# A change to a kernel

A Trainium2 kernel in Tile. Each change is traced through the code before it is run; then its result is given, and at the end why.

## The inputs

From the reference program:

~~~python
D_MODEL = 1024
BATCH = 1
SEQ = 1024
DEPTH = 2
N_MIXERS = 2
HEAD_DIM = 64
ATTN_HEADS = D_MODEL // HEAD_DIM
ATTN_WIDTH = ATTN_HEADS * HEAD_DIM
DILATED_GROUPS = ((128, 1), (512, 4), (2048, 16))
N_GROUPS_A = len(DILATED_GROUPS)
ATTN_IN_COLS = 3 * N_GROUPS_A * ATTN_WIDTH + ATTN_WIDTH
REL_BUCKETS = 32
REL_MAX_DIST = 2048
SSM_WIDTH = D_MODEL
SSM_GROUP = 16
SSM_N_GROUPS = SSM_WIDTH // SSM_GROUP
SSM_STATE = 64
N_ATTN_LAYERS = (DEPTH + 1) // 2
N_SSM_LAYERS = DEPTH // 2
EPS = 1e-6
NEG = -1e30
kernel_name = "hybrid_dilated_attn_s5_interleaved"
_drawn_inputs = setup_inputs
def setup_inputs(seed: int = 0) -> dict:
    key = jax.random.key(seed)
    ks = jax.random.split(key, 24)
    nrm = jax.random.normal
    f = jnp.float32
    NA, NS, D = N_ATTN_LAYERS, N_SSM_LAYERS, D_MODEL
    G, P, C, E = SSM_N_GROUPS, SSM_STATE, SSM_GROUP, SSM_WIDTH
    x = nrm(ks[0], (BATCH, SEQ, D), f)
    rel_bias = 0.5 * nrm(ks[1], (REL_BUCKETS, ATTN_HEADS), f)
    attn_pre_norm = 1.0 + 0.05 * nrm(ks[2], (NA, D), f)
    attn_w_in = nrm(ks[3], (NA, D, ATTN_IN_COLS), f) * D ** -0.5
    attn_w_out = nrm(ks[4], (NA, ATTN_WIDTH, D), f) * ATTN_WIDTH ** -0.5
    attn_post_norm = 1.0 + 0.05 * nrm(ks[5], (NA, D), f)
    ssm_pre_norm = 1.0 + 0.05 * nrm(ks[6], (NS, D), f)
    ssm_w_in = nrm(ks[7], (NS, D, 2 * E), f) * D ** -0.5
    ssm_a_re = -0.5 + 0.01 * nrm(ks[8], (NS, G, P), f)
    ssm_a_im = math.pi * jnp.arange(P, dtype=f)[None, None, :] + 0.01 * nrm(ks[9], (NS, G, P), f)
    ssm_log_dt = jax.random.uniform(ks[10], (NS, G), f, math.log(1e-3), math.log(1e-1))
    ssm_b_re = nrm(ks[11], (NS, G, P, C), f) * (2 * C) ** -0.5
    ssm_b_im = nrm(ks[12], (NS, G, P, C), f) * (2 * C) ** -0.5
    ssm_c_re = nrm(ks[13], (NS, G, C, P), f) * (2 * P) ** -0.5
    ssm_c_im = nrm(ks[14], (NS, G, C, P), f) * (2 * P) ** -0.5
    ssm_d = nrm(ks[15], (NS, E), f)
    ssm_w_glu = nrm(ks[16], (NS, E, E), f) * E ** -0.5
    ssm_b_glu = 0.02 * nrm(ks[17], (NS, E), f)
    ssm_w_out = nrm(ks[18], (NS, E, D), f) * E ** -0.5
    ssm_post_norm = 1.0 + 0.05 * nrm(ks[19], (NS, D), f)
    return {"x": x, "rel_bias": rel_bias,
            "attn_pre_norm": attn_pre_norm, "attn_w_in": attn_w_in,
            "attn_w_out": attn_w_out, "attn_post_norm": attn_post_norm,
            "ssm_pre_norm": ssm_pre_norm, "ssm_w_in": ssm_w_in,
            "ssm_a_re": ssm_a_re, "ssm_a_im": ssm_a_im, "ssm_log_dt": ssm_log_dt,
            "ssm_b_re": ssm_b_re, "ssm_b_im": ssm_b_im,
            "ssm_c_re": ssm_c_re, "ssm_c_im": ssm_c_im, "ssm_d": ssm_d,
            "ssm_w_glu": ssm_w_glu, "ssm_b_glu": ssm_b_glu,
            "ssm_w_out": ssm_w_out, "ssm_post_norm": ssm_post_norm}
def setup_inputs(seed=0):
    import zlib
    import numpy as np
    out = dict(_drawn_inputs(seed))
    spreads = {}
    factors = {'ssm_a_re': 200.0,
     'ssm_b_glu': 8.0,
     'ssm_a_im': 34.56,
     'ssm_log_dt': 37.744,
     'ssm_b_re': 48.256,
     'ssm_b_im': 48.016,
     'ssm_c_re': 47.824,
     'ssm_c_im': 48.304}
    for name, (base, spread) in spreads.items():
        noise = np.random.default_rng([zlib.crc32(name.encode()), seed]).standard_normal(out[name].shape)
        drawn = base * np.exp(spread * noise) if base else spread * noise
        out[name] = __import__('jax').numpy.asarray(drawn.astype(out[name].dtype))
    for name, factor in factors.items():
        out[name] = (out[name] * factor).astype(out[name].dtype)
    return out
~~~

## The kernel

This version passes the check below. Parts that the changes do not touch are left out, as marked.

~~~python
import math
from contextlib import ExitStack
import numpy as np
import concourse.bass as bass
import concourse.tile as tile
from concourse import mybir
F32 = mybir.dt.float32
F32R = mybir.dt.float32r
I32 = mybir.dt.int32
AF = mybir.ActivationFunctionType
ALU = mybir.AluOpType
PSUM = bass.MemoryType.PSUM
# ... lines 13 to 40 left out
    def slot(self, name, dt=F32, tag=None):
# ... lines 42 to 61 left out
def split(c, hi, lo, src, scale=None, engine=None):
    nc = c.nc
    if scale is None:
# ... lines 65 to 72 left out
        raw = c.wraw.tile([P, KT * P], F32, tag="wraw", name="wraw")
# ... lines 74 to 96 left out
class Behind:
    def __init__(self, c):
        self.c, self.last = c, None
    def __call__(self, make):
        if self.last is None:
# ... lines 102 to 172 left out
def load_bias(c, p, g):
    t = c.attn.tile([P, 2, 256], F32, tag="T", name="T", bufs=1)
    at = 0 if g < 2 else P
# ... lines 176 to 180 left out
    at = (S - t0) // ORD[g] - n
# ... lines 182 to 185 left out
    at = t0 // ORD[g]
# ... lines 187 to 205 left out
        at = i % 4 * P
# ... lines 207 to 220 left out
class Quads:
    def __init__(self, c):
# ... lines 223 to 252 left out
        self.sums = [t2[:, 0:2], t2[:, 2:4], t3[:, 0:2]]
# ... lines 254 to 258 left out
    def quad(self, raw, order, product, banks, use):
# ... lines 260 to 266 left out
        def weights(i):
# ... lines 268 to 286 left out
        for i in order:
            w = weights(i)
            if accs[ACC[i]] is None:
                accs[ACC[i]] = banks(ACC[i])
            acc = accs[ACC[i]]
            product(i, self.rows[i], w, acc)
# ... lines 293 to 295 left out
            with c.tc.high_priority(AHEAD):
                for b, ps in enumerate(acc):
                    p1, u2, u3 = (self.at(s, b) for s in self.sums)
# ... lines 299 to 312 left out
    def values(self, a, ch):
# ... lines 314 to 323 left out
        def product(i, r, w, acc):
# ... lines 325 to 335 left out
        self.at = lambda s, b: s[:, b]
        self.quad(quarters, [0, 1, 5, 6, 4, 3, 2], product, banks, use)
# ... lines 338 to 359 left out
    scr = c.wraw.tile([P, D], F32, tag="wraw", name="scr")
# ... lines 361 to 376 left out
        O.append(c.outs.tile([P, S], F32, tag="O", name=f"O{g}", bufs=4))
    return O[g]
class Unit:
# ... lines 380 to 390 left out
                t = c.wraw.tile([P, KT * P], F32, tag="wraw", name="wraw")
# ... lines 392 to 394 left out
    def weights(self, i):
        c = self.c
        b11, b21, b12, b22 = self.b11, self.b21, self.b12, self.b22
        one, two = c.nc.vector, c.nc.vector if self.first else c.nc.gpsimd
        if i == 5:
            one.tensor_tensor(b12, b22, b12, op=ALU.subtract)
            one.tensor_tensor(b11, b12, b11, op=ALU.add)
        src = {0: b11, 1: b21, 5: b11, 6: b12, 4: b11, 3: b21, 2: b22}[i]
        w = self.w[i] = c.wsp.tile([P, 2, H], F32R, tag="w", name="wqk")
        c.last_lo = split(c, w[:, 0], w[:, 1], src, engine=two).ins
        if i == 5:
            two.tensor_tensor(b21, b21, b11, op=ALU.subtract)
            two.tensor_tensor(b11, b22, b11, op=ALU.subtract)
    def product(self, i):
# ... lines 409 to 419 left out
    def sums(self, i):
# ... lines 421 to 441 left out
    def qk(self, i):
        c, g = self.c, self.g
        if i == 1:
            self.q, self.k = ([c.attn.tile([P, S], F32R, tag=x + y, name=x + y, bufs=1) for y in "hl"] for x in "qk")
# ... lines 446 to 454 left out
    def load_v(self, n):
        c, p, g = self.c, self.p, self.g
        vp = self.vp = c.attn.tile([P, 4, P], F32, tag="vp", name="vp", bufs=1)
# ... lines 458 to 460 left out
        for dst, at, step in parts:
            src = bass.AP(c.v_dr.tensor, off + at * H, [[o * H, P], [step * H, dst.shape[1]], [1, P]])
# ... lines 463 to 465 left out
    def split_v(self, n):
        c, vp = self.c, self.vp
# ... lines 468 to 488 left out
        parts, at = [], 0
# ... lines 490 to 509 left out
    def exps(self, u, x):
# ... lines 511 to 527 left out
    def split_weights(self, u, x):
# ... lines 529 to 544 left out
    def T(self, u, x):
# ... lines 546 to 550 left out
    def PV(self, u, x):
        c, nc = self.c, self.c.nc
        weights, vs = self.ph.pop((u, x)), self.v
        if self.g == 2:
            hi, lo = weights[0]
# ... lines 556 to 558 left out
        else:
            po = c.pso.tile([P, H], F32, tag="pso", name="pso")
            jobs = []
            for bank, ws in zip(self.banks(u), weights):
# ... lines 563 to 571 left out
    def store(self, u, x):
# ... lines 573 to 590 left out
    pt = c.pst.tile([P, H], F32, tag="pst", name="ptm")
    nc.tensor.transpose(pt[0:32, 0:P], ms, c.ident)
    mt = c.small.tile([32, P], F32, tag="mt", name="mt", bufs=1)
    src = pt[0:32, 0:P][:, ::-1]
    dr = c.ms_dr
    off = dr.offset + (c.pair * 3 + g) * 4096
    if g == 2:
        nc.scalar.copy(mt, src)
        nc.sync.dma_start(bass.AP(dr.tensor, off, [[P, 32], [1, P]]), mt)
        return
    if g == 0:
        md, sv, dims = mt.rearrange("p (i n) -> p i n", i=8), src.rearrange("p (n i) -> p i n", i=8), [[16, 8], [P, 8], [1, 16]]
    else:
        md, sv, dims = mt.rearrange("p (b n) -> p b n", b=2), src.rearrange("p (n b) -> p b n", b=2), [[64, 8], [512, 2], [1, 64]]
    nc.scalar.copy(md, sv)
    for n in range(4):
        nc.sync.dma_start(bass.AP(dr.tensor, off + n * 1024, dims), md[8 * n:8 * n + 8])
def merge_load(c, p):
    cm, e, d = c.compact
    src = bass.AP(c.ms_dr.tensor, c.ms_dr.offset + p * 3 * 4096, [[32, 64], [2048, 6], [1, 32]])
    c.nc.sync.dma_start(cm.rearrange("p g m n -> p (g m) n"), src)
def merge_maxima(c):
    nc = c.nc
    cm, e, d = c.compact
    m, s = cm[:, :, 0], cm[:, :, 1]
    mx, den = d[:, 0], d[:, 1]
    nc.vector.tensor_tensor(mx, m[:, 0], m[:, 1], op=ALU.max)
    nc.vector.tensor_tensor(mx, mx, m[:, 2], op=ALU.max)
    nc.vector.tensor_tensor(e, m, mx.unsqueeze(1).to_broadcast([64, 3, 32]), op=ALU.subtract)
    nc.scalar.activation(e, e, AF.Exp)
def merge_weights(c, p):
    nc = c.nc
    cm, e, d = c.compact
    s, den = cm[:, :, 1], d[:, 1]
    nc.vector.tensor_tensor(s, s, e, op=ALU.mult)
    nc.vector.tensor_tensor(den, s[:, 0], s[:, 1], op=ALU.add)
    nc.vector.tensor_tensor(den, den, s[:, 2], op=ALU.add)
    nc.vector.reciprocal(den, den)
    nc.vector.scalar_tensor_tensor(e, e, 0.5, den.unsqueeze(1).to_broadcast([64, 3, 32]), op0=ALU.mult, op1=ALU.mult)
    off = c.wt_dr.offset + p * 3 * 2048
    nc.sync.dma_start(bass.AP(c.wt_dr.tensor, off, [[32, 64], [2048, 3], [1, 32]]), e)
def weights_of(c, p, g):
    if g:
        w = c.wraw.tile([P, S], F32, tag="wraw", name="mw")
    else:
        w = c.outs.tile([P, S], F32, tag="O", name="mw", bufs=4)
    off = c.wt_dr.offset + (p * 3 + g) * 2048
    for h in range(2):
        c.nc.sync.dma_start(w[HEADS[h]], bass.AP(c.wt_dr.tensor, off + h * S, [[0, 64], [1, S]]))
    return w
class Program:
    def __init__(self, c):
        self.c, self.last = c, {}
    def __call__(self, job, *args):
        instructions = self.c.nc.cur_bb.bb.instructions
        before = len(instructions)
        with ExitStack() as es:
            for i in self.last.values():
                es.enter_context(self.c.tc.issue_after(i))
            job(*args)
        for i in self.c.nc.cur_bb.bb.instructions[before:]:
            if i.engine in IN_ORDER:
                self.last[i.engine] = i
def attn_units(c, w_in):
    nc, tc = c.nc, c.tc
    units = [Unit(c, m) for m in range(24)]
    c.outputs = [[] for _ in range(8)]
    step = Program(c)
    units[0].load(w_in)
    for i in (0, 1, 5):
        units[0].weights(i)
    for m in range(26):
        cur = units[m] if m < 24 else None
        one = units[m - 1] if 1 <= m < 25 else None
        two = units[m - 2] if m >= 2 else None
        nxt = units[m + 1] if m + 1 < 24 else None
        def run(*steps):
            for unit, name, *args in steps:
                if unit is not None:
                    step(getattr(unit, name), *args)
        if one and one.g == 0:
            extra = rotations(c, one.p)
        elif two and c.merge is not None:
            if two.g == 0:
                step(merge_weights, c, c.merge)
            extra = merge(c, c.merge, c.outputs[c.merge], two.g)
            if two.g == 1:
                c.merge = None
        else:
            extra = iter(())
# ... lines 681 to 692 stand in the diff
            c.pair = two.p
# ... lines 694 to 704 stand in the diff
            merge_load(c, two.p)
            if two.p < 7:
                step(merge_maxima, c)
                c.merge = two.p
            else:
                c.last = c.outputs[7]
def merge(c, p, O, part):
    nc = c.nc
    halves = [slice(n * H, n * H + H) for n in range(2)]
    for g in ((2, 0), (1,))[part]:
        for n, cols in enumerate(halves):
            w = c.slot("mw", tag="b")
            off = c.wt_dr.offset + (p * 3 + g) * 2048 + n * H
            for h in range(2):
                nc.sync.dma_start(w[HEADS[h]], bass.AP(c.wt_dr.tensor, off + h * S, [[0, 64], [1, H]]))
            nc.gpsimd.tensor_tensor(O[g][:, cols], O[g][:, cols], w, op=ALU.mult)
            yield
    for cols in halves:
        nc.gpsimd.tensor_tensor(O[2][:, cols], O[2][:, cols], O[part][:, cols], op=ALU.add)
        yield
    if part == 0:
        return
    if p >= EARLY:
        for cols in halves:
            w = c.slot("mg", tag="b")
            nc.sync.dma_start(w, c.g_dr[p, :, cols])
            nc.gpsimd.tensor_tensor(O[2][:, cols], O[2][:, cols], w, op=ALU.mult)
            yield
    nc.sync.dma_start(c.on_dr[p], O[2])
def merge_last(c, O, w):
    nc = c.nc
    for g in range(3):
        nc.vector.tensor_tensor(O[g], O[g], w[g], op=ALU.mult)
        if g:
            nc.gpsimd.tensor_tensor(O[g], O[g], O[g - 1], op=ALU.add)
    g7 = c.wraw.tile([P, S], F32, tag="wraw", name="mg")
    nc.sync.dma_start(g7, c.g_dr[7])
    nc.vector.tensor_tensor(O[2], O[2], g7, op=ALU.mult)
    return O[2]
def row_tile(pool, th, kh, part):
    return pool.tile([P, 4, H], F32R, tag=f"a{th}{kh}{part}", name=f"h{part}{th}{kh}")
def attention(c, a):
    nc, tc = c.nc, c.tc
    c.h = h = []
    c.w_engine = nc.vector
    c.merge = c.compact = None
    with tc.tile_pool(name="vphase", bufs=1, side="right", reuse_waits="tile") as pool:
        for th in range(2):
            h.append([Halves(*(row_tile(pool if th > kh else c.pa, th, kh, x) for kh in range(2))) for x in "hl"])
        c.vslot = lambda n, dt: (pool if n in (2, 3, 10, 11) else c.pf).tile([P, 4, H], dt, tag=f"v{n}", name=f"v{n}")
        tabs = pool.tile([P, 11, 2, 32], F32, tag="tabs", name="tabs")
        pairs = [(tabs[:, k, 0, :], tabs[:, k, 1, :]) for k in range(11)]
        c.apow, c.bfac, c.rot = pairs[0:3], pairs[3], pairs[4:11]
        c.vextra = pool.tile([P, 256], F32, tag="extra", name="extra")
        src = a["attn_pre_norm"]
        gs = c.vslot(10, F32).rearrange("p (a b) x -> p a (b x)", a=2)
        gain, sq = gs[:, 0], gs[:, 1]
        xs = [x.rearrange("p (a b) x -> p a (b x)", a=2)[:, n] for x in (c.vslot(k, F32) for k in (8, 9, 6, 7)) for n in range(2)]
        def load_x(i):
            c.last_x = nc.sync.dma_start(xs[i], a["x"][i * P:(i + 1) * P, :]).ins
        load_x(0)
        grow, ones = [c.slot("grow", tag="b")[0:1] for _ in range(2)], c.slot("ones", tag="a")[0:1, 0:P]
        for n, t in enumerate(grow):
            nc.sync.dma_start(t, bass.AP(src.tensor, src.offset + n * H, [[0, 1], [1, H]]))
        zeros, idle = c.slot("zeros", F32R, tag="a"), c.psl.tile([P, H], F32, tag="psl", name="idle")
        nc.vector.memset(f32(zeros), 0.0)
        def wait(n):
            for _ in range(n):
                nc.tensor.matmul(idle, zeros[:, 0:P], zeros, start=True, stop=True)
        wait(IDLE)
        nc.vector.memset(ones, 1.0)
        ident = c.slot("ident")[:, 0:P]
        nc.sync.dma_start(ident, a["ident"])
        c.raw_first = [x[:, 2 * n:2 * n + 2] for x in (c.vslot(4, F32), c.vslot(5, F32)) for n in range(2)]
        for n in range(4):
            if n == 2:
                load_x(1)
            nc.sync.dma_start(c.raw_first[n], a["w_v"][0, n])
        load_x(2)
        nc.vector.tensor_copy(c.identr, ident)
        pgs = [c.pst.tile([P, H], F32, tag="pst", name="pg") for _ in range(2)]
        for ps, t in zip(pgs, grow):
            last = nc.tensor.matmul(ps, ones, t, start=True, stop=True)
        with tc.issue_after(last.ins):
            wait(IDLE)
        def rows(i, splits=None):
# ... lines 791 to 798 left out
    c.attn = c.es_attn.enter_context(tc.tile_pool(name="attn", bufs=1, side="right", reuse_waits="tile"))
    attn_units(c, a["w_in"])
    return h
def in_order(c, srcs, h, use, after=None, start=None, ws=()):
    t = 0
    def one(e, th, ps):
# ... lines 805 to 810 left out
    if start == "block":
        jobs = [(e, th) + ((c.psj, "psj"), (c.psl, "psl"))[th] for th in range(2) for e in range(2)]
        pss = [pool.tile([P, H], F32, tag=tag, name="psb") for _, _, pool, tag in jobs]
        for ks in (range(KT - 2), range(KT - 2, KT)):
            for ps, (e, th, _, _) in zip(pss, jobs):
                proj_part(c, ps, ws[e], h[th], ks)
                if ks[0]:
                    one(e, th, ps)
    elif start == "half":
        for e in range(2):
            one(e, 0, proj_half(c, ws[e], h[0]))
        pss = [c.psj.tile([P, H], F32, tag="psj", name="psj") for _ in range(2)]
        for part in range(2):
            cs = slice(part * 256, part * 256 + 256)
            for e in range(2):
                proj_part(c, pss[e][:, cs], ws[e], [x[:, :, cs] for x in h[1]], range(KT), part == 0)
                if part:
                    one(e, 1, pss[e])
    c.wide = int(start == "half")
    pairs = 2 if start == "half" else 0
    for e in range(len(ws), len(srcs) - pairs):
        w = load_w(c, srcs[e])
        for th in range(2):
            one(e, th, proj_half(c, w, h[th]))
# ... lines 835 to 837 left out
    for th in range(2):
        for e, w in ws:
            one(e, th, proj_half(c, w, h[th]))
# ... lines 841 to 846 left out
def attn_gate(c, a, h):
# ... lines 848 to 877 left out
    weights = []
    def step(t):
        if t < 7 - EARLY:
            early(EARLY + t)
        if t == 1:
            with c.tc.issue_after(c.last_hi), c.tc.issue_after(c.early_lo):
                merge_maxima(c)
                merge_weights(c, 7)
        c.wide = int(t >= 3)
        if t == 2 * EARLY - 2:
            with c.tc.high_priority(AHEAD):
                weights.extend(weights_of(c, 7, g) for g in range(3))
    ws = {}
    for t, (p, th) in enumerate(((0, 0), (0, 1), (1, 0), (1, 1), (2, 0), (3, 0), (2, 1), (3, 1))):
# ... lines 892 to 894 left out
        step(t)
    c.wide = c.banks = 0
    merged = merge_last(c, c.last, weights)
# ... lines 898 to 960 left out
        x = c.wraw.tile([P, D], F32, tag="wraw", name="xr")
# ... lines 962 to 974 left out
    t = c.outs.tile([P, D], F32, tag="O", name="post", bufs=4)
# ... lines 976 to 1006 left out
class Vec:
    def __init__(self, c, scr):
        self.nc, self.scr, self.at = c.nc, scr, 0
# ... lines 1010 to 1016 left out
    def ts(self, out, a, s1, op0, s2=None, op1=None):
        if s2 is None:
# ... lines 1019 to 1029 left out
        at = self.at
# ... lines 1031 to 1048 left out
        self.at = at
    def sincos(self, sn, cs, x, n):
        A, M = ALU.add, ALU.mult
        at = self.at
# ... lines 1053 to 1089 left out
        self.at = at
# ... lines 1091 to 1143 left out
class Prep:
    def __init__(self, c, a, v):
        nc = c.nc
        self.c, self.a = c, a
        O = []
# ... lines 1149 to 1193 left out
                self.raw[et + k] = t[:, 256 * k:256 * k + 256].rearrange("p (r k s x) -> p r k s x", r=2, k=4, s=2)
        self.made = {}
    def powers(self, et):
        c, nc = self.c, self.c.nc
        ps = slice(et * 4, et * 4 + 4)
        raw = self.raw[et]
        ca = outers(c, [c.wraw.tile([P, D], F32, tag="wraw", name=f"ca{n}") for n in range(2)], self.tmp,
                    [y[:, ps] for y in self.cp], [raw[:, n, :, 1] for n in range(2)], True)
        for n in range(2):
            for s in range(2):
                dst = bass.AP(c.ca_dr.tensor, c.ca_dr.offset + (et * 2 + n) * 64 * 1152 + s * 144, [[1152, 64], [288, 4], [1, 144]])
                nc.sync.dma_start(dst, ca[n][HEADS[s]])
        z = outers(c, [c.slot(x, tag="b") for x in ("zr", "zi")], self.tmp, [y[:, ps] for y in self.bp], [raw[:, n, :, 0] for n in range(2)])
        for n in range(2):
            for s in range(2):
                nc.vector.tensor_copy(self.bd[HEADS[s], n, :, 16 * s:16 * s + 16], z[n][HEADS[s], :, 0:16])
        self.made[et] = ca, z
    def products(self, et):
        c, nc = self.c, self.c.nc
        ps = slice(et * 4, et * 4 + 4)
        ca, z = self.made.pop(et)
        pk = c.pst.tile([P, H], F32, tag="pst", name="pk")
        with c.tc.high_priority(AHEAD):
            for n in range(2):
                for k in range(4):
                    nc.tensor.matmul(pk[32 * k:32 * k + 32, 0:P], self.bd[:, n, k, :], ca[n][:, k, 0:128],
                                     start=n == 0, stop=n == 1, skip_group_check=True)
        Ks = c.slot("Ks", tag="a")[:, 0:P]
        nc.scalar.copy(Ks, pk[:, 0:P])
        nc.gpsimd.tensor_tensor(self.dd, c.dsk[:, et:et + 1].to_broadcast([P, 16]), self.mask, op=ALU.mult)
        nc.gpsimd.tensor_tensor(Ks[:, 0:16], Ks[:, 0:16], self.dd, op=ALU.add)
        nc.sync.dma_start(bass.AP(c.k_dr.tensor, c.k_dr.offset + et * 8 * 16 * 240 + 112, [[240, P], [1, P]]), Ks)
        for b in range(2):
            BT = c.slot("BT", tag="b").rearrange("p (g r s) -> p r g s", g=4, r=2)
            for k in range(2):
                pt = c.pst.tile([P, H], F32, tag="pst", name="ptb")
                for n in range(2):
                    nc.tensor.transpose(pt[:, n * P:(n + 1) * P], z[n][:, 2 * b + k, :], c.ident)
                nc.scalar.copy(BT[:, :, 2 * k:2 * k + 2], pt[:, 0:256].rearrange("p (r g s) -> p r g s", r=2, g=2))
            nc.sync.dma_start(c.bt_dr[et, :, b * H:b * H + H], BT.rearrange("p r g s -> p g r s"))
def outers(c, out, tmp, w, x, neg=False, engine=None):
    v = engine or c.nc.vector
    j, n = w[0].shape[2], x[0].shape[2]
    shape = [P, 4, j, n]
    o, i, t = (y[:, 0:4 * j * n].rearrange("p (k j x) -> p k j x", k=4, j=j) for y in out + [tmp])
    wr, wi = (y.unsqueeze(3).to_broadcast(shape) for y in w)
    xr, xi = (y.unsqueeze(2).to_broadcast(shape) for y in x)
    v.tensor_tensor(o, xr, wr, op=ALU.mult)
    v.tensor_tensor(t, xi, wi, op=ALU.mult)
    v.tensor_tensor(o, o, t, op=ALU.subtract)
    v.tensor_tensor(i, xr, wi, op=ALU.mult)
    v.tensor_tensor(t, xi, wr, op=ALU.mult)
    if neg:
        v.scalar_tensor_tensor(i, i, -1.0, t, op0=ALU.mult, op1=ALU.subtract)
    else:
        v.tensor_tensor(i, i, t, op=ALU.add)
    return [y[:, 0:4 * j * n].rearrange("p (k x) -> p k x", k=4) for y in out]
def rotations(c, et):
    nc = c.nc
    v = nc.gpsimd
    t = c.attn.tile([P, 192], F32, tag="rotc", name="rotc", bufs=1)
    for at, off, w in ((0, 0, 16), (128, S, 8)):
        src = bass.AP(c.tab_dr.tensor, c.tab_dr.offset + off + et * 4 * w, [[S + H, P], [32 * w, 2], [1, 4 * w]])
        nc.sync.dma_start(t[:, at:at + 8 * w].rearrange("p (n x) -> p n x", n=2), src)
    rot2 = [[t[:, at + n * 4 * w:at + (n + 1) * 4 * w].rearrange("p (k x) -> p k x", k=4) for n in range(2)]
            for at, w in ((0, 16), (128, 8))]
    shape = [P, 4, 8, 16]
    xr, xi = (y.unsqueeze(2).to_broadcast(shape) for y in rot2[0])
    wr, wi = (y.unsqueeze(3).to_broadcast(shape) for y in rot2[1])
    def store(n, t):
        for s in range(2):
            dst = bass.AP(c.rot_dr.tensor, c.rot_dr.offset + (et * 3 + n) * 64 * S + s * P, [[S, 64], [256, 4], [1, P]])
            nc.sync.dma_start(dst, t[HEADS[s]].rearrange("p (k x) -> p k x", k=4))
    for part in range(2):
        out, tmp = c.slot("rt", tag="b"), c.slot("rtmp", tag="b")
        o, t = (x.rearrange("p (k j x) -> p k j x", k=4, j=8) for x in (out, tmp))
        v.tensor_tensor(o, xr, wi if part else wr, op=ALU.mult)
        yield
        v.tensor_tensor(t, xi, wr if part else wi, op=ALU.mult)
        yield
        v.tensor_tensor(o, o, t, op=ALU.add if part else ALU.subtract)
        store(part, out)
        yield
    nc.scalar.activation(tmp, out, AF.Copy, scale=-1.0)
    store(2, tmp)
def bview(ap, n):
    return ap.unsqueeze(2).to_broadcast([ap.shape[0], ap.shape[1], n])
class Ssm:
    def __init__(self, c, a, et):
        self.c, self.a, self.et = c, a, et
def ssm_loads(self):
    c, et = self.c, self.et
    nc = c.nc
    def tl(name, w=128):
        return c.ssm.tile([P, 8, w], F32, name=name, tag=name, bufs=2)
    self.BT, self.Cg, self.Sg = tl("BT"), tl("Cg"), tl("Sg")
    dr = c.rot_dr
    nc.sync.dma_start(self.BT, c.bt_dr[et].rearrange("p (g x) -> p g x", g=8))
    for hf in HEADS:
        nc.sync.dma_start(self.Cg[hf].rearrange("p g x -> p (g x)"),
                          bass.AP(dr.tensor, dr.offset + et * 3 * 64 * S, [[S, 64], [1, S]]))
    nc.sync.dma_start(self.Sg.rearrange("p g x -> p (g x)"),
                      bass.AP(dr.tensor, dr.offset + (et * 3 + 1) * 64 * S, [[S, P], [1, S]]))
def ssm_taps(self):
    c, et = self.c, self.et
    if et % 4 == 0:
        c.taps.append(c.pb.tile([P, 4, 8, P], F32, tag=("b1", "b3")[et // 4], name="taps"))
    t = self.M = c.taps[et // 4][:, et % 4]
    self.CA = c.ssm.tile([P, 8, 144], F32, name="CA", tag="CA", bufs=2)
    with c.tc.issue_after(self.load_U.ins):
        for m in range(8):
            src = bass.AP(c.k_dr.tensor, c.k_dr.offset + et * 8 * 16 * 240 + 16 * m, [[240, 16], [16 * 240, 8], [1, 128]])
            c.nc.sync.dma_start(t[16 * m:16 * m + 16], src)
        c.nc.sync.dma_start(self.CA, c.ca_dr[et].rearrange("p (g x) -> p g x", g=8))
def ssm_input(self):
    c = self.c
    self.U = c.ssm.tile([P, 8, P], F32, name="U", tag="U", bufs=3)
    self.load_U = c.nc.sync.dma_start(self.U, c.u_dr[self.et].rearrange("p (g n) -> p g n", g=8))
def ssm_states1(self):
    ssm_states(self, 1)
def ssm_states(self, half=0):
    c, et, BT, Cg, Sg = self.c, self.et, self.BT, self.Cg, self.Sg
    nc = c.nc
    U = self.U
    lo, hi = slice(0, 64), slice(64, 128)
    if et < 7 or half == 0:
        X2 = c.outs.tile([P, D], F32, tag="O", name="X", bufs=4).rearrange("p (b g n) -> p b g n", b=2, g=4)
        self.X = [X2[:, b] for b in range(2)]
    for b in (half,) if et == 7 else range(2):
        gs = slice(b * 4, b * 4 + 4)
        T1, T2 = (c.ssm.tile([P, 4, P], F32, name=n, tag=n, bufs=2) for n in ("T1", "T2"))
        X = self.X[b]
        pv = c.psl.tile([P, 4, P], F32, tag="psl", name="pv")
        for j in range(4):
            nc.tensor.matmul(pv[:, j, :], BT[:, b * 4 + j, :], U[:, b * 4 + j, :], start=True, stop=True)
        nc.vector.tensor_tensor(T1, Cg[:, gs], pv, op=ALU.mult)
        nc.vector.tensor_tensor(T2[lo], Sg[lo, gs], pv[hi], op=ALU.mult)
        nc.vector.tensor_tensor(T2[hi], Sg[hi, gs], pv[lo], op=ALU.mult)
        nc.gpsimd.tensor_tensor(T1, T1, T2, op=ALU.add)
        for j in range(4):
            g = et * 8 + b * 4 + j
            nc.vector.tensor_tensor_scan(T1[:, j], c.rho[:, g:g + 1].to_broadcast([P, P]),
                                         T1[:, j], 0.0, op0=ALU.mult, op1=ALU.add)
        nc.gpsimd.tensor_tensor(X[:, :, 1:P], Cg[:, gs, 0:P - 1], T1[:, :, 0:P - 1], op=ALU.mult)
        nc.gpsimd.memset(X[:, :, 0:1], 0.0)
        nc.vector.tensor_tensor(T2[lo], Sg[lo, gs], T1[hi], op=ALU.mult)
        nc.vector.tensor_tensor(T2[hi], Sg[hi, gs], T1[lo], op=ALU.mult)
        c.last_X = nc.vector.tensor_tensor(X[:, :, 1:P], X[:, :, 1:P], T2[:, :, 0:P - 1], op=ALU.subtract).ins
def ssm_outputs(self):
    c, et, U, M, CA = self.c, self.et, self.U, self.M, self.CA
    nc = c.nc
    for b in range(2):
        X = self.X[b]
        T1, T2 = (c.ssm.tile([P, 4, P], F32, name=n, tag=n, bufs=2) for n in ("Y1", "Y2"))
        py = c.pso.tile([P, 4, P], F32, tag="pso", name="py")
        for j in range(4):
            g = b * 4 + j
            nc.tensor.matmul(py[:, j, :], M[:, g, :], U[:, g, :], start=True, stop=False)
            nc.tensor.matmul(py[:, j, :], CA[:, g, 16:144], X[:, j, :], start=False, stop=True)
        nc.scalar.activation(T1, py, AF.Copy, scale=0.5)
        nc.scalar.activation(T2, py, AF.Square)
        nc.gpsimd.tensor_scalar(T2, T2, 0.044715, 1.0, op0=ALU.mult, op1=ALU.add)
        nc.gpsimd.tensor_tensor(T2, T2, T1, op=ALU.mult)
        nc.scalar.activation(T2, T2, AF.Tanh, scale=2.0 * math.sqrt(2.0 / math.pi))
        nc.vector.scalar_tensor_tensor(T1, T2, 1.0, T1, op0=ALU.add, op1=ALU.mult)
        nc.sync.dma_start(c.y_dr[et, :, b * H:b * H + H].rearrange("p (g n) -> p g n", g=4), T1)
# ... lines 1360 to 1362 left out
def layer1(c, a, h1, ws):
# ... lines 1364 to 1379 left out
    at = [[] for _ in range(40)]
# ... lines 1381 to 1386 left out
    def run(t):
        for stage, e in at[t + 1]:
            if stage is ssm_loads and e == 1:
                with tc.issue_after(groups[0].load_U.ins):
                    stage(groups[e])
            else:
                stage(groups[e])
    def use(e, th, ps):
        (use_u if e < 8 else use_z)(e % 8, th, ps)
    run(-1)
    in_order(c, [a["ssm_w_in"][e] for e in range(16)], h1, use, run, start="half", ws=ws)
    for t in range(32, 39):
        run(t)
# ... lines 1400 to 1406 left out
    ring = [x[:, n * H:n * H + H] for x in (c.outs.tile([P, D], F32, tag="O", name="gy", bufs=4) for _ in range(3)) for n in range(2)]
# ... lines 1408 to 1448 left out
        c.wraw = pool("wraw", bufs=2)
        c.wsp = pool("wsp", bufs=4)
        c.ring = pool("ring", bufs=1)
        c.outs = pool("outs", bufs=1)
# ... lines 1453 to 1493 left out
        z112 = c.outs.tile([P, D], F32, tag="O", name="z112", bufs=4)[:, 0:8 * 112]
# ... lines 1495 to 1507 left out
                rw = c.wraw.tile([P, H], F32, tag="wraw", name="wfr")
# ... lines 1509 to 1532 left out
def layout1(inp):
    a = {k: np.asarray(v) for k, v in inp.items()}
    cg = np.ascontiguousarray
    def col(x):
        return cg(x.reshape(8, 128).T)
# ... lines 1538 to 1582 left out
~~~

## The check

Each version is built for the chip and then run in the instruction-level simulator with its race detector on. The run must end, and the outputs must be finite and agree with the reference within bounds. A version can fail by a data race, a semaphore race, a deadlock, NaN or inf, wrong values, a read of memory that it has not written, or a refusal by the build. The simulator fills memory that was never written with NaN and refuses most reads of bytes that still belong to an earlier tile. Tile gives a tile its slot at its first write; tiles of one tag take their slots in the order in which the code first writes them, while other ready work may be reordered; a deadlock over slots is found when the kernel is built.

## Change 1, to the kernel above

~~~diff
--- before.py
+++ after.py
@@ -681,12 +681,12 @@
         def more(n):
             for _ in range(n):
                 step(next, extra, None)
-        run((cur, "product", 0), (cur, "sums", 0), (cur, "weights", 6),
-            (two, "exps", 1, 1), (two, "PV", 0, 1), (two, "T", 1, 0), (two, "store", 0, 1), (two, "split_weights", 1, 0),
+        run((cur, "product", 0), (two, "split_weights", 0, 1), (cur, "sums", 0), (cur, "weights", 6),
+            (two, "exps", 1, 1), (two, "PV", 0, 1), (two, "T", 1, 0), (two, "split_weights", 1, 0), (two, "store", 0, 1),
             (cur, "weights", 4))
         more(0 if two and two.g == 0 else 1)
         run((cur, "product", 1), (cur, "sums", 1), (one, "logits", 0),
-            (two, "PV", 1, 0), (two, "T", 1, 1), (two, "store", 1, 0), (two, "split_weights", 1, 1), (cur, "weights", 3))
+            (two, "PV", 1, 0), (two, "T", 1, 1), (two, "split_weights", 1, 1), (two, "store", 1, 0), (cur, "weights", 3))
         more(2)
         run((cur, "product", 5), (cur, "sums", 5), (one, "logits", 1), (two, "PV", 1, 1))
         if two:
@@ -694,11 +694,11 @@
             step(put_ms, c, two.g, two.ms)
         run((one, "split_v", 0), (one, "load_v", 1), (two, "store", 1, 1), (one, "exps", 0, 0), (cur, "weights", 2),
             (nxt, "load", w_in))
-        more(5)
+        more(3)
         run((cur, "product", 6), (cur, "sums", 6), (one, "logits", 2), (one, "exps", 0, 1), (cur, "product", 4),
-            (cur, "sums", 4), (one, "split_v", 1), (cur, "load_v", 0), (one, "T", 0, 0), (one, "split_weights", 0, 0),
+            (cur, "sums", 4), (one, "T", 0, 0), (one, "split_weights", 0, 0), (one, "split_v", 1), (cur, "load_v", 0),
             (one, "logits", 3), (nxt, "weights", 0), (cur, "qk", 1), (cur, "qk", 4), (cur, "product", 3), (cur, "qk", 3),
-            (nxt, "weights", 1), (one, "PV", 0, 0), (one, "T", 0, 1), (one, "store", 0, 0), (one, "split_weights", 0, 1),
+            (nxt, "weights", 1), (one, "PV", 0, 0), (one, "T", 0, 1), (one, "store", 0, 0),
             (one, "exps", 1, 0), (nxt, "weights", 5), (cur, "product", 2), (cur, "sums", 2), (cur, "qk", 2))
         more(9)
         if two and two.g == 2:
~~~

### Trace

1. Hunks, in order.
 - Trip head: `(two, "split_weights", 0, 1)` now follows `(cur, "product", 0)`. It reads what `T(0, 1)` left and fills `self.ph[(0, 1)]`.
 - `split_weights` for (1, 0) and (1, 1) now precede `store` of (0, 1) and (1, 0).
 - `more(5)` becomes `more(3)`, which moves steps of `rotations` and `merge` (tag "b" slots, the `O` tiles, `rot_dr`, `on_dr`).
 - `T(0, 0)` and `split_weights(0, 0)` move ahead of `split_v(1)` and `load_v(0)`.
 - The trip's old `(one, "split_weights", 0, 1)` is removed.

2. Is `ph[(0, 1)]` filled before `PV(0, 1)` pops it? Unit 4 is `one` at m=5 and runs `T` there. At m=6 it is `two`; the split stands before `(two, "PV", 0, 1)`. Unit 23 is `two` at m=25, where the list still runs. Each unit gets exactly one such split, so the dictionary order closes.

3. The `T(0, 1)` result now lives past `exps(1, 0)`, `product 2`, `sums 2`, `qk 2` and the next `product 0`. Could one of these need its PSUM slot? The bodies of `T`, `exps`, `qk` and `sums` are left out, so no PSUM count can be formed. `put_ms`, which takes tag "pst", comes after the split.

4. V path: `split_v(1)` of `one` still precedes `(cur, "load_v", 0)`, which reuses the one `vp` buffer, and still precedes `PV(0, 0)`. Moving `T` ahead of it changes neither relation.

5. Do 14 calls still exhaust each generator? `rotations` has 6 yields and finishes on call 7. `merge` part 0 has 4 multiplies and 2 adds, and returns on call 7. Part 1 has 2 multiplies, 2 adds and up to 2 gate multiplies, then writes `on_dr` on call 7. All finish within the trip: no work is lost, so values and `on_dr` are complete.

6. Where do those calls fall? With `two.g == 0` the counts are 0, 2, 3, 9. Before `more(9)`, 5 calls have run; formerly 7 had. In the other trips the counts are 1, 2, 3, 9, so 6 have run. For `rotations`, call 7 (the activation and `store(2, tmp)`) slips past the projection steps, holding two "b" slots longer. Whether those steps use tag "b" is not printed.

7. Which tile waits on `merge` part 0? The outputs are `c.outs.tile([P, S], F32, tag="O", name=f"O{g}", bufs=4)`, appended in order of g. The `merge_load` test at `two.g == 2` and the `two.g == 0` test next trip fit m = 3p + g. Take m=5: `two` is unit 3 (p=1, g=0), `one` is unit 4 (p=1, g=1), `c.merge` is 0. Live "O" tiles are pair 0's O0, O1, O2 and pair 1's O0, the last provided that `store(0, 0)` already made it at m=4. That is 4 of 4.

8. At m=5, `(one, "store", 0, 0)` asks for pair 1's O1. It needs pair 0's O0 released. O0 is last read by `O[2][:, cols] + O[part][:, cols]` with part=0: call 5 for columns 0–511, call 6 for columns 512–1023. Call 6 now stands in `more(9)`, after that store. Previously calls 3 to 7 all stood before it.

9. Can call 6 overtake? It is a gpsimd add issued through `step`, under `issue_after` of the last instruction of each engine in `IN_ORDER`. If gpsimd is among those (the set is not printed), the add queues behind `(nxt, "weights", 5)`, whose `split(..., engine=two)` has `two` = `nc.gpsimd` unless `first`. Its source comes from `one.tensor_tensor(b12, b22, b12, op=ALU.subtract)` on vector. With the store on vector, that subtract is behind the store, which waits for the slot: store → O0's release → call 6 → gpsimd split → vector subtract → store. With the store on scalar, later scalar work of `exps` or of the split could close the same ring; those lines are not printed.

10. Other "O" trips: at m=6, `one.g == 2` needs pair 0's O1, whose last read is call 4 of part 1, and 6 calls have run by then. At m=7, `one.g == 0` needs pair 0's O2, finished at call 7 of m=6. Only the trips with `two.g == 0` break, from m=5 to m=20.

11. Weighing: step 8 leaves a first write of an "O" tile ahead of the last read of the tile it replaces, with all four slots held. Tile would order the accesses, so a race or stale read is less likely than a cycle over slots. What stays open is whether `store(0, 0)` itself makes the tile, and the contents of `IN_ORDER`. The forecast is a deadlock found at build, first at m=5.

Verdict before the run: it deadlocks (chance of passing: 21 in 100).

### Result

The version deadlocked.

~~~text
DeadlockException: Deadlock detected!
Tile rotc_7093 (needed by I-7094, InstDMACopy from kernel.py::1257) is waiting for a slot of tag 'rotc' (without tag= or offset=, a tile's tag is its name) of pool 'attn' (bufs=1); all of that tag's slots are held by rotc_6010.
Tile wraw_5808 (needed by I-5809, InstDMACopy from kernel.py::392) is waiting for a slot of tag 'wraw' (without tag= or offset=, a tile's tag is its name) of pool 'wraw' (bufs=2); all of that tag's slots are held by wraw_5441, wraw_5443.
Tile vp_5795 (needed by I-5796, InstDMACopy from kernel.py::463) is waiting for a slot of tag 'vp' (without tag= or offset=, a tile's tag is its name) of pool 'attn' (bufs=1); all of that tag's slots are held by vp_5520.
Tile T_5858 (needed by I-5859, InstDMACopy from kernel.py::177) is waiting for a slot of tag 'T' (without tag= or offset=, a tile's tag is its name) of pool 'attn' (bufs=1); all of that tag's slots are held by T_5522.
Tile O1_5587 (needed by I-5588, InstTensorCopy from kernel.py::587) is waiting for a slot of tag 'O' of pool 'outs' (bufs=4); all of that tag's slots are held by O0_4158, O0_5201, O1_4516, O2_4851.
If the tiles on a line above must be live at the same time, raise bufs= for their tag or give some of them another tag.
  line 1579, in kernel: with tile.TileContext(nc, schedule_with_timeline_sim=True) as tc:
~~~

## Trying a fix

Steps 8 and 9 found it: O1_5587, likely written by `store(0, 0)`, waits for O0_4158, last read by call 6 of `merge` part 0; only calls 1 to 5 precede the store. `more(3)` set this off; a repair can supply one more call there.

~~~diff
--- before.py
+++ after.py
@@ -695,5 +695,5 @@
         run((one, "split_v", 0), (one, "load_v", 1), (two, "store", 1, 1), (one, "exps", 0, 0), (cur, "weights", 2),
             (nxt, "load", w_in))
-        more(3)
+        more(4)
         run((cur, "product", 6), (cur, "sums", 6), (one, "logits", 2), (one, "exps", 0, 1), (cur, "product", 4),
             (cur, "sums", 4), (one, "T", 0, 0), (one, "split_weights", 0, 0), (one, "split_v", 1), (cur, "load_v", 0),
~~~

With `two.g == 0` the counts become 0, 2, 4, 9, so call 6, the second add that reads O0, precedes `store(0, 0)`; call 7 only returns. Elsewhere 1 + 2 + 4 = 7 calls finish `rotations` and part 1 early, as in the passing kernel. The reordered splits stay. Their left-out slot counts, above all the longer life of what `T(0, 1)` leaves, could hide a second fault, but trips before this one raised none in the message. Chance of passing: 86 in 100.

The patched version passed the check.

The pass confirms that one more call before the store is enough; the patched version was not run on a chip. The patch cures the fault: it restores a needed read ahead of the write. It gives up one of the two calls that the change postponed and keeps the moved splits, not tested singly. `more(1)` at the first count would also give six calls, so the extra call need not be added at `more(3)`; that form was not run. That `store` writes the tile was a guess at left-out lines.

## Why change 1 failed

The rule that decides the case comes from `bufs=4` and the yields of `merge`: with all four "O" slots taken, the last read of the oldest tile must not be ordered behind the first write that wants its slot. Before the change `more(5)` protected these lines, with 0 + 2 + 5 = 7 calls ahead of the store. The message does not print the ring through `issue_after`; step 9's ring remains likely.

On a chip. The build stops while the instructions are being ordered, so no program exists and nothing reaches a chip.

The trace in hindsight. Step 8 decided it, with step 7's count of four live tiles.

Step 5 is false for pairs below `EARLY`: "then writes `on_dr` on call 7". Without the gate loop there are 2 + 2 = 4 yields, so the write comes on call 5. Step 10's "finished at call 7 of m=6" inherits this for pair 0 if `EARLY` exceeds 0 (value not printed); its conclusion stands.

`IN_ORDER` remains unprinted. The PSUM doubt in step 3 is answered by the patched version, which keeps the moved `(two, "split_weights", 0, 1)` and passed. Step 6's doubt on tag "b" is not settled: in the patched version 1 + 2 + 4 = 7 calls finish `rotations` before `more(9)`.

To carry over. When a change alters how many steps of an interleaved generator run before a given point, count which yield holds the last read of each old tile. Where all slots of the tag are held, check that no dependency, queue order or `issue_after` puts that read behind the first write that needs that tile's slot; a read that stands later in the code but is free of the write may still run first.
